# A change to a kernel

A Trainium2 kernel in raw Bass. Each change is traced through the code before it is run; then its result is given, and at the end why.

## The inputs

From the reference program:

~~~python
D_MODEL = 2048
BATCH = 1
SEQ = 512
DEPTH = 1
D_MIX = D_MODEL
D_ATTN = D_MIX // 2
D_CONV = D_MIX - D_ATTN
ATTN_HEAD_DIM = 64
ATTN_VALUE_DIM = 2 * ATTN_HEAD_DIM
N_ATTN_HEADS = D_ATTN // ATTN_VALUE_DIM
QK_COLS = N_ATTN_HEADS * 2 * ATTN_HEAD_DIM
V_COLS = N_ATTN_HEADS * ATTN_VALUE_DIM
GLU_COLS = 2 * D_CONV
D_IN_PROJ = 2 * QK_COLS + V_COLS + GLU_COLS
CONV_WIDTH = 31
QUERY_BLOCK = 128
REL_BUCKETS = 32
REL_MAX_EXACT = REL_BUCKETS // 2
REL_MAX_DISTANCE = 128
PEER_HEADS = 8
PEER_N_KEYS = 128
PEER_N_EXPERTS = PEER_N_KEYS * PEER_N_KEYS
PEER_KEY_DIM = 256
PEER_HALF_DIM = PEER_KEY_DIM // 2
PEER_TOPK = 16
PEER_TOKEN_BLOCK = 128
LN_EPS = 1e-5
DEEPNORM_ALPHA = (2.0 * DEPTH) ** 0.25
DEEPNORM_BETA = (8.0 * DEPTH) ** -0.25
kernel_name = "hybrid_diffattn_conformer_peer_deepnorm"
_drawn_inputs = setup_inputs
def setup_inputs(seed: int = 0) -> dict:
    key = jax.random.key(seed)
    ks = jax.random.split(key, 24)
    f32 = jnp.float32
    nrm = lambda k, shape: jax.random.normal(k, shape, f32)
    L = DEPTH
    return {
        "x": nrm(ks[0], (BATCH, SEQ, D_MODEL)),
        "w_in": nrm(ks[1], (L, D_MODEL, D_IN_PROJ)) * D_MODEL ** -0.5,
        "b_glu": 0.02 * nrm(ks[2], (L, GLU_COLS)),
        "conv_w": nrm(ks[3], (L, CONV_WIDTH, D_CONV)) * CONV_WIDTH ** -0.5,
        "conv_b": 0.02 * nrm(ks[4], (L, D_CONV)),
        "conv_ln_g": 1.0 + 0.02 * nrm(ks[5], (L, D_CONV)),
        "conv_ln_b": 0.02 * nrm(ks[6], (L, D_CONV)),
        "lambda_q1": 0.1 * nrm(ks[7], (L, ATTN_HEAD_DIM)),
        "lambda_k1": 0.1 * nrm(ks[8], (L, ATTN_HEAD_DIM)),
        "lambda_q2": 0.1 * nrm(ks[9], (L, ATTN_HEAD_DIM)),
        "lambda_k2": 0.1 * nrm(ks[10], (L, ATTN_HEAD_DIM)),
        "subln_g": 1.0 + 0.02 * nrm(ks[11], (L, ATTN_VALUE_DIM)),
        "rel_bias": 0.1 * nrm(ks[12], (REL_BUCKETS, N_ATTN_HEADS)),
        "w_out": nrm(ks[13], (L, D_MIX, D_MODEL)) * (D_MIX ** -0.5) * DEEPNORM_BETA,
        "ln1_g": 1.0 + 0.02 * nrm(ks[14], (L, D_MODEL)),
        "ln1_b": 0.02 * nrm(ks[15], (L, D_MODEL)),
        "peer_wq": nrm(ks[16], (L, D_MODEL, PEER_HEADS * PEER_KEY_DIM)) * D_MODEL ** -0.5,
        "peer_keys": nrm(ks[17], (L, PEER_HEADS, 2, PEER_N_KEYS, PEER_HALF_DIM)) * PEER_HALF_DIM ** -0.5,
        "peer_u": nrm(ks[18], (L, PEER_N_EXPERTS, D_MODEL)) * D_MODEL ** -0.5,
        "peer_v": nrm(ks[19], (L, PEER_N_EXPERTS, D_MODEL)) * DEEPNORM_BETA,
        "ln2_g": 1.0 + 0.02 * nrm(ks[20], (L, D_MODEL)),
        "ln2_b": 0.02 * nrm(ks[21], (L, D_MODEL)),
    }
def setup_inputs(seed=0):
    import zlib
    import numpy as np
    out = dict(_drawn_inputs(seed))
    spreads = {}
    factors = {'b_glu': 2.91,
     'conv_ln_g': 2.832,
     'conv_ln_b': 3.117,
     'lambda_q2': 3.453,
     'lambda_k2': 5.172,
     'ln2_g': 8.247,
     'ln2_b': 7.945,
     'lambda_q1': 3.561,
     'lambda_k1': 4.627,
     'subln_g': 2.932}
    for name, (base, spread) in spreads.items():
        noise = np.random.default_rng([zlib.crc32(name.encode()), seed]).standard_normal(out[name].shape)
        drawn = base * np.exp(spread * noise) if base else spread * noise
        out[name] = __import__('jax').numpy.asarray(drawn.astype(out[name].dtype))
    for name, factor in factors.items():
        out[name] = (out[name] * factor).astype(out[name].dtype)
    return out
~~~

## The kernel

This version passes the check below. Parts that the changes do not touch are left out, as marked.

~~~python
import math
from contextlib import ExitStack, contextmanager
import numpy as np
import concourse.bass as bass
from concourse import mybir
from concourse.alu_op_type import AluOpType as ALU
F32 = mybir.dt.float32
F32R = mybir.dt.float32r
BF16 = mybir.dt.bfloat16
U32 = mybir.dt.uint32
ACT = mybir.ActivationFunctionType
AX_X = mybir.AxisListType.X
P = 128
T = 512
TT = T // P
D = 2048
KT = D // P
CB = 512
HEADS = 8
DH = 64
DC = 1024
CT = DC // P
TAPS = 31
BUCKETS = 32
MAX_EXACT = BUCKETS // 2
MAX_DISTANCE = 128
PH = 8
NK = 128
TOPK = 16
HC = 2 * PH
EPS = 1e-5
ALPHA = 2.0 ** 0.25
LAMBDA_INIT = 0.8 - 0.6 * math.exp(-0.3 * 0)
MASKED = -1.0e30
TAKEN = -3.0e38
QK_COLS = HEADS * 2 * DH
V_COL0 = 2 * QK_COLS
GLU_COL0 = V_COL0 + HEADS * 2 * DH
PIECES = 4
LOADS = KT // PIECES
B_QK, B_V, B_OUT, B_WQ, BLOCKS = 4, 8, 10, 14, 18
GROUPS = NK // PIECES
ROUTE_CHUNKS = 6
GATE_CHUNKS = 4
QUADS = P // 4 // GATE_CHUNKS
STORE_CHUNKS = 4
AHEAD = TT * (ROUTE_CHUNKS + GATE_CHUNKS) + STORE_CHUNKS
AHEAD_GROUPS = AHEAD // PIECES
BV = 640
SPAN = T + P - 1
def bucket_ranges():
    out = [[] for _ in range(BUCKETS)]
    for n in range(T):
        b = n
        if n >= MAX_EXACT:
            b = MAX_EXACT + int(math.log(n / MAX_EXACT) / math.log(MAX_DISTANCE / MAX_EXACT) * (BUCKETS - MAX_EXACT))
            b = min(b, BUCKETS - 1)
        out[b].append(n)
    return [(o[0], o[-1]) if o else None for o in out]
class Steps:
    def __init__(self, eng, sem, start=0):
        self.eng, self.sem, self.total = eng, sem, start
    def __call__(self, ins):
        self.total = self.total + 1
        return ins.then_inc(self.sem, 1)
    def wait(self, behind=0):
        self.eng.wait_ge(self.sem, self.total - behind)
    @contextmanager
    def loop(self, start, end, per):
        before = self.total
        with self.eng.Fori(start, end) as i:
            self.total = before + (i - start) * per
            yield i
        self.total = before + (end - start) * per
def layer(nc, x, w_in, b_glu, conv_w, conv_b, conv_ln_g, conv_ln_b, lq1, lk1, lq2, lk2, subln_g,
          rel_bias, w_out, ln1_g, ln1_b, peer_wq, peer_keys, peer_u, peer_v, ln2_g, ln2_b, out):
    bias_rows = nc.dram_tensor("bias_rows", [HEADS, BV], F32, kind="Internal")
    gates = nc.dram_tensor("gates", [NK, NK, T], F32, kind="Internal")
    acts = nc.dram_tensor("acts", [NK, NK, T], F32, kind="Internal")
    scores_d = nc.dram_tensor("scores", [TT, P, HC * NK], F32, kind="Internal")
    resid = nc.dram_tensor("resid", [TT, P, D], F32, kind="Internal")
    top = [16512]
    def place(name, shape, dt, at=None):
        size = int(np.prod(shape[1:])) * {F32: 4, F32R: 4, BF16: 2, U32: 4}[dt]
        if at is None:
            at = top[0]
            top[0] += (size + 31) // 32 * 32
        return nc.alloc_sbuf_tensor_at(name, shape, dt, offset=at), at, at + size
    def fixed(name, shape, dt):
        return place(name, shape, dt)[0]
    actT = fixed("actT", [P, 2, KT, T], F32R)
    raw, RAW, _ = place("raw", [P, 2, PIECES, CB], F32)
    hl, HL, _ = place("hl", [P, PIECES, 2, CB], F32R)
# ... lines 94 to 112 left out
    X = top[0]
    END = 229344
    def region(name, shape, dt, at):
        h, _, end = place(name, shape, dt, at)
        assert end <= END, (name, end - END)
        return h, (end + 31) // 32 * 32
# ... lines 119 to 155 left out
    gbuf, e_ = region("gbuf", [P, NK, P], F32, X)
# ... lines 157 to 160 left out
    raw_v, e_ = region("raw_v", [P, 2, PIECES, CB], F32, X)
    gb2, _ = region("gb2", [P, 2, D], F32, X)
    hl_v, e_ = region("hl_v", [P, PIECES, 2, CB], F32R, e_)
# ... lines 164 to 168 left out
    with ctx:
        psum = ctx.enter_context(nc.psum_tensor("psum", [P, 8, CB], F32))
        def sem(name):
            return ctx.enter_context(nc.semaphore(name))
# ... lines 173 to 245 left out
        g_mm = sem("g_mm")
        g_ev = sem("g_ev")
        g_out = [sem(f"g_out{r}") for r in range(4)]
# ... lines 249 to 259 left out
        ut_lo = sem("ut_lo")
# ... lines 261 to 264 left out
        w_lo = sem("w_lo")
# ... lines 266 to 269 left out
        RT_STEPS = 136
        PARAMS = 11 * 16
        PRODUCTS = ((0, 0), (0, 1), (1, 0))
        def wait_bank(eng, b, c):
            if c < 3:
                eng.wait_ge(bank_done, b * 3 + (c + 1))
            else:
                eng.wait_ge(piece_used, b * KT + (KT + PIECES))
        block = ctx.enter_context(nc.Block())
        @block.sync
        def _(sp):
            for tt in range(TT):
                sp.dma_start(xrow[:, tt, :], x[0, tt * P:(tt + 1) * P, :]).then_inc(x_in[tt], 16)
            def load(n, slot, w, row, col, dst=raw):
                if not (isinstance(n, int) and n < 2):
                    sp.wait_ge(piece_lo, n * PIECES - PIECES)
                src = w[0, bass.ds(row, PIECES * P), bass.ds(col, CB)]
                sp.dma_start(dst[:, slot, :, :], src.rearrange("(j p) c -> p j c", p=P)).then_inc(raw_in[slot], 16)
            def load_block(b, w, col, r0=0):
                for r in range(r0, LOADS):
                    load(b * LOADS + r, r % 2, w, r * PIECES * P, col)
# ... lines 291 to 302 left out
            sp.wait_ge(bv_built, 1)
            sp.dma_start(bias_rows.ap(), bv[:, :]).then_inc(bias_out, 16)
            load_block(0, w_in, glu_col[0], 2)
            for b in range(1, B_QK):
                load_block(b, w_in, glu_col[b])
            sp.wait_ge(bias_out, 16)
            def load_bias(h, slot):
                sp.dma_start(bias_t[:, slot, :],
                             bass.AP(bias_rows, h * BV, [[1, P], [1, T]])).then_inc(bias_in[slot], 16)
# ... lines 312 to 326 left out
            sp.wait_ge(at_pv, HEADS * TT + 2)
            for n, v in enumerate((ln1_g, ln1_b)):
                sp.dma_start(gb1[:, n, :], bass.AP(v.tensor, v.offset, [[0, P], [1, D]])).then_inc(gb_in, 16)
            load_block(B_OUT, w_out, 0, 2)
# ... lines 331 to 336 left out
            for tt in range(TT):
                sp.wait_ge(acc_ok, tt + 1)
                sp.dma_start(resid.ap()[tt], acc[:, tt, :]).then_inc(res_st, 16)
            for tt in range(TT):
                sp.wait_ge(sc_ok, 4 * tt + 4)
                sp.dma_start(scores_d.ap()[tt], sc_all[:, tt, :]).then_inc(sc_st, 16)
            sp.wait_ge(sc_st, TT * 16)
            def load_scores(tt):
                sp.dma_start(sc[:, :, :].rearrange("p h n -> p (h n)"), scores_d.ap()[tt]).then_inc(sc_in, 16)
            def load_u(n, slot):
                if not (isinstance(n, int) and n < 2):
                    sp.wait_ge(ut_ps, n * 4 - 4)
                sp.dma_start(u_in[:, slot, :], peer_u[0, bass.ds(n * P, P), :]).then_inc(u_ld[slot], 16)
            def store_acts(n, slot):
                sp.wait_ge(gelu_ok, n + 3)
                sp.dma_start(acts.ap()[bass.ds(n, 1), :, :].rearrange("a j t -> j (a t)"), act_o[:, slot, :]
                             ).then_inc(act_st[slot], 16)
            def load_weights(m, c):
                sp.wait_ge(w_made, m + 1)
                sp.dma_start(gate_in[:, c, :], gates.ap()[bass.ds(m, 1), :, :].rearrange("a j t -> j (a t)")
                             ).then_inc(g_ld[c], 16)
                sp.wait_ge(w_lo, m + 1)
                sp.wait_ge(act_st[c % 2], (m - (c % 2)) * 8 + 32)
                sp.dma_start(act_in[:, c, :], acts.ap()[bass.ds(m, 1), :, :].rearrange("a j t -> j (a t)")
                             ).then_inc(act_ld[c], 16)
            def load_v(g, c):
                load((g + BLOCKS) * LOADS + c, c % 2, peer_v, g * (PIECES * P), c * CB, raw_v)
            for s in range(2):
                sp.sem_inc(act_st[s], 16)
            sp.wait_ge(piece_lo, BLOCKS * KT)
            load_u(0, 0)
            load_u(1, 1)
            load_scores(0)
            n0 = 0
            for tt in range(TT):
                with sp.Fori(0, ROUTE_CHUNKS // 2) as i:
                    for c in range(2):
                        load_u(i * 2 + (n0 + c + 2), c)
                        store_acts(i * 2 + (n0 + c), c)
                n0 += ROUTE_CHUNKS
                if tt + 1 < TT:
                    sp.wait_ge(rt, RT_STEPS * (tt + 1))
                    load_scores(tt + 1)
                with sp.Fori(0, GATE_CHUNKS // 2) as i:
                    for c in range(2):
                        load_u(i * 2 + (n0 + c + 2), c)
                        store_acts(i * 2 + (n0 + c), c)
                n0 += GATE_CHUNKS
                sp.wait_ge(g_ev, 32 * (tt + 1) + 2)
                for r in range(4):
                    i4 = slice(r * NK // 4, (r + 1) * NK // 4)
                    sp.dma_start(gates.ap().rearrange("i j t -> j i t")[:, i4, tt * P:(tt + 1) * P],
                                 gbuf[:, i4, :]).then_inc(g_out[r], 16)
            sp.wait_ge(g_mm, T + 8)
            for tt in range(TT):
                sp.dma_start(acc[:, tt, :], resid.ap()[tt]).then_inc(res_in, 16)
            with sp.Fori(0, STORE_CHUNKS // 2) as i:
                for c in range(2):
                    load_u(i * 2 + (n0 + c + 2), c)
                    store_acts(i * 2 + (n0 + c), c)
            n0 += STORE_CHUNKS
            assert n0 == AHEAD
            for r in range(4):
                sp.wait_ge(g_out[r], TT * 16)
            for c in range(4):
                load_weights(c, c)
            load_v(0, 0)
            load_v(0, 1)
            def group_loads(g, with_u, last_u, last):
                for c in range(4):
                    if c < 2:
                        load_v(g, c + 2)
                    elif not last:
                        load_v(g + 1, c - 2)
                    if not last:
                        load_weights(g * 4 + (4 + c), c)
                    n = g * 4 + (AHEAD + c)
                    if with_u:
                        if not (last_u and c >= 2):
                            load_u(n + 2, c % 2)
                        store_acts(n, c % 2)
            with sp.Fori(0, GROUPS - AHEAD_GROUPS - 1) as g:
                group_loads(g, True, False, False)
            group_loads(GROUPS - AHEAD_GROUPS - 1, True, True, False)
            with sp.Fori(GROUPS - AHEAD_GROUPS, GROUPS - 1) as g:
                group_loads(g, False, False, False)
            group_loads(GROUPS - 1, False, False, True)
            sp.wait_ge(piece_lo, (BLOCKS + GROUPS) * KT)
            for n, v in enumerate((ln2_g, ln2_b)):
                sp.dma_start(gb2[:, n, :], bass.AP(v.tensor, v.offset, [[0, P], [1, D]])).then_inc(ln2_in, 16)
            for tt in range(TT):
                sp.wait_ge(ln_y, TT + tt + 1)
                sp.dma_start(out[0, tt * P:(tt + 1) * P, :], acc[:, tt, :]).then_inc(y_out, 16)
            sp.wait_ge(y_out, TT * 16)
            for s in range(2):
                sp.wait_ge(act_st[s], NK // 2 * 16 + 16)
        @block.gpsimd
        def _(pool):
            nc.gpsimd.memset(ident[:, :], 0.0).then_inc(consts, 1)
            nc.gpsimd.memset(ones[:, :], 1.0).then_inc(consts, 1)
            nc.gpsimd.iota(iota_row[:, :], pattern=[[1, P]], base=0, channel_multiplier=0,
                           allow_small_or_imprecise_dtypes=True).then_inc(consts, 1)
            nc.gpsimd.iota(iota_top[:, :], pattern=[[1, TOPK]], base=0, channel_multiplier=0,
                           allow_small_or_imprecise_dtypes=True).then_inc(consts, 1)
            nc.gpsimd.memset(map_scale[:, :], DH ** -0.5).then_inc(consts, 1)
            pool.wait_ge(consts, 5)
            nc.gpsimd.affine_select(out=ident[:, :], in_=ident[:, :], compare_op=ALU.not_equal, fill=1.0,
                                    base=0, pattern=[[-1, P]], channel_multiplier=1).then_inc(consts, 1)
            nc.gpsimd.affine_select(out=map_scale[:, 0:1], in_=map_scale[:, 0:1], compare_op=ALU.is_gt, fill=0.0,
                                    base=DH, pattern=[[0, 1]], channel_multiplier=-1).then_inc(consts, 1)
            nc.gpsimd.affine_select(out=map_scale[:, 1:2], in_=map_scale[:, 1:2], compare_op=ALU.is_ge, fill=0.0,
                                    base=-DH, pattern=[[0, 1]], channel_multiplier=1).then_inc(consts, 1)
            pool.wait_ge(consts, 8)
            def lows(p, k0, k1, raw=raw, hl=hl):
                for k in range(k0, k1):
                    slot = k % PIECES
                    pool.wait_ge(piece_hi, p + (k + 1))
                    nc.gpsimd.tensor_tensor(hl[:, slot, 1, :], raw[:, k // PIECES % 2, slot, :],
                                            hl[:, slot, 0, :].bitcast(F32), ALU.subtract).then_inc(piece_lo, 1)
            lows(0, 0, PIECES)
            with pool.Fori(0, B_OUT) as b:
                lows(b * KT, PIECES, KT + PIECES)
            for ct in range(CT):
                pool.wait_ge(cl_hi, ct + 1)
                nc.gpsimd.tensor_tensor(actT[:, 1, CT + ct, :], conv_y[:, ct, :],
                                        actT[:, 0, CT + ct, :].bitcast(F32), ALU.subtract).then_inc(cl_lo, 1)
            pool.wait_ge(qk_ok, 4 * 4 + 8)
            with pool.Fori(0, HEADS) as h:
                pool.wait_ge(at_log, h * TT + 4)
                for m in range(2):
                    nc.gpsimd.tensor_tensor(qz[:, m, :], qk[:, bass.ds(h, 1), :].rearrange("p a t -> p (a t)"),
                                            bass.AP(map_scale, m, [[2, P], [0, T]]), ALU.mult).then_inc(qz_ok, 1)
            with pool.Fori(B_OUT, BLOCKS - 1) as b:
                lows(b * KT, PIECES, KT + PIECES)
            lows((BLOCKS - 1) * KT, PIECES, KT)
            def u_low(n, kq):
                pool.wait_ge(ut_raw, n * 4 + (kq + 3))
                nc.gpsimd.tensor_tensor(utT[:, kq, 1, :, :], ut_raw_s[:, kq % 2, :, :],
                                        utT[:, kq, 0, :, :].bitcast(F32), ALU.subtract).then_inc(ut_lo, 1)
            with pool.Fori(0, AHEAD) as n:
                for kq in range(4):
                    u_low(n, kq)
            def weight_lows(n, c):
                pool.wait_ge(w_hi, n + 1)
                nc.gpsimd.tensor_tensor(w_hl[:, c, 1, :], act_in[:, c, :], w_hl[:, c, 0, :].bitcast(F32),
                                        ALU.subtract).then_inc(w_lo, 1)
            pool.sem_inc(w_lo, 4)
            lows(BLOCKS * KT, 0, PIECES, raw_v, hl_v)
            for c in range(4):
                weight_lows(c, c)
            with pool.Fori(0, GROUPS - 1) as g:
                lows((g + BLOCKS) * KT, PIECES, KT + PIECES, raw_v, hl_v)
                for c in range(4):
                    weight_lows(g * 4 + (4 + c), c)
            lows((BLOCKS + GROUPS - 1) * KT, PIECES, KT, raw_v, hl_v)
        @block.scalar
        def _(act):
            def highs(p, load0, k0, k1, raw=raw, hl=hl):
                for k in range(k0, k1):
                    slot, rs = k % PIECES, k // PIECES % 2
                    if slot == 0:
                        act.wait_ge(raw_in[rs], load0 * 32 + 16 * (k // PIECES // 2 + 1))
                    act.wait_ge(piece_used, p + (k + 1))
                    nc.scalar.activation(hl[:, slot, 0, :], raw[:, rs, slot, :], ACT.Copy).then_inc(piece_hi, 1)
            def block_highs(b, k0=PIECES, k1=KT + PIECES, raw=raw, hl=hl):
                highs(b * KT, b, k0, k1, raw, hl)
            act.sem_inc(sig_ok, 4)
            act.sem_inc(at_o, 1)
            act.sem_inc(qk_ok, 8)
            act.sem_inc(qp_ok, 8)
            act.sem_inc(g_ev, 2)
            act.sem_inc(gelu_ok, 2)
            block_highs(0, 0, PIECES)
            act.wait_ge(chan_t, 1)
            nc.scalar.activation(chan[:, :, :], psum[:, 7, 0:CT * (TAPS + 5)].rearrange("p (c r) -> p c r", c=CT),
                                 ACT.Copy).then_inc(chan_ok, 1)
            def transposed_highs(base):
                for u in range(TT * 4):
                    tt, kq = u // 4, u % 4
                    act.wait_ge(tr_ps, base + u + 1)
                    nc.scalar.activation(actT[:, 0, 4 * kq:4 * kq + 4, tt * P:(tt + 1) * P],
                                         psum[:, u % 4, :].rearrange("p (k t) -> p k t", k=4),
                                         ACT.Copy).then_inc(tr_hi, 1)
# ... lines 520 to 523 left out
            with act.Fori(0, 2) as j:
                block_highs(j * 2)
                act.wait_ge(glu_ok, j * 4 + 4)
                for c in range(4):
                    wait_bank(act, j * 2, c)
                    nc.scalar.activation(sig[:, c, :], psum[:, c, :], ACT.Sigmoid,
                                         bias=chan[:, bass.ds(j * 4 + c, 1), TAPS + 4:TAPS + 5].rearrange("p a b -> p (a b)")
                                         ).then_inc(sig_ok, 1)
                block_highs(j * 2 + 1)
            with act.Fori(0, 2) as i:
                for half in range(2):
                    block_highs(i * 2 + (B_QK + half))
                    for c in range(4):
                        wait_bank(act, i * 2 + (B_QK + half), c)
# ... lines 538 to 544 left out
            for half in range(2):
                block_highs(B_V + half)
                if half == 0:
                    for c in range(4):
# ... lines 549 to 564 left out
            def exps(s, t):
                act.wait_ge(at_max, s + 1)
                for m in range(2):
                    e = ex[:, t % 2, m, 0:(t + 1) * P]
                    nc.scalar.activation(e, e, ACT.Exp, bias=neg_max[:, t % 2, m:m + 1],
                                         accum_out=esum[:, t % 2, m:m + 1]).then_inc(at_exp, 1)
            def keep_head(h):
                act.wait_ge(at_pv, h * TT + (TT + 2))
                act.wait_ge(at_o, h + 1)
                o = qk[:, bass.ds(h, 1), :].rearrange("p a t -> p (a t)")
                nc.scalar.activation(o, psum[:, 6, :], ACT.Copy)
                for t in range(TT):
                    last = nc.scalar.activation(junk[:, t, :], psum[:, 6, t * P:(t + 1) * P], ACT.Square,
                                                accum_out=ms[:, bass.ds(h * TT + t, 1)])
                last.then_inc(at_o, 1)
            def attention_heads(h, last):
                for k in range(2 * TT):
                    s, t = h * TT + k, k % TT
                    if not (last and k == 2 * TT - 1):
                        exps(s + 1, (t + 1) % TT)
                    act.wait_ge(at_tr, s + 2)
                    act.wait_ge(at_pv, s + 1)
                    nc.scalar.activation(pT[:, t % 2, 0:(t + 1) * P], psum[:, 4 + t % 2, 0:(t + 1) * P],
                                         ACT.Copy).then_inc(at_pt, 1)
                    if k == TT:
                        keep_head(h)
                keep_head(h + 1)
# ... lines 592 to 608 left out
            for r in range(4):
                act.wait_ge(keys_t, r + 1)
                nc.scalar.activation(keysT[:, 4 * r:4 * r + 4, :], psum[:, 4 + r, :].rearrange("p (k n) -> p k n", k=4),
                                     ACT.Copy).then_inc(keys_ok, 1)
            for b in range(B_WQ, BLOCKS):
                half = b % 2
                block_highs(b, PIECES, KT + PIECES if b + 1 < BLOCKS else KT)
                for c in range(4):
                    wait_bank(act, b, c)
                    nc.scalar.activation(qp[:, 4 * (b - B_WQ) + c, :], psum[:, 4 * half + c, :], ACT.Copy).then_inc(qp_ok, 1)
            act.wait_ge(res_st, TT * 16)
            for tt in range(TT):
                for r in range(4):
                    act.wait_ge(sc_ps, 4 * tt + r + 1)
                    nc.scalar.activation(sc_all[:, tt, 4 * r * NK:4 * (r + 1) * NK],
                                         psum[:, 4 * (tt % 2) + r, :], ACT.Copy).then_inc(sc_ok, 1)
            def u_high(n, kq, keep_raw):
                squares = psum[:, 4 + kq % 2, :].rearrange("p (k e) -> p k e", k=4)
                act.wait_ge(ut_ps, n * 4 + (kq + 1))
                act.wait_ge(ut_used, n * 4 + (kq + 1))
                nc.scalar.activation(utT[:, kq, 0, :, :], squares, ACT.Copy).then_inc(ut_hi, 1)
                if keep_raw:
                    act.wait_ge(ut_lo, n * 4 + (kq + 1))
                    nc.scalar.activation(ut_raw_s[:, kq % 2, :, :], squares, ACT.Copy).then_inc(ut_raw, 1)
            def gelu(n, c):
                act.wait_ge(ut_used, n * 4 + 8)
                act.wait_ge(act_st[c % 2], (n - (c % 2)) * 8 + 16)
                nc.scalar.activation(act_o[:, c % 2, :], psum[:, 6 + c % 2, :], ACT.Gelu).then_inc(gelu_ok, 1)
            def weight_highs(m, c):
                act.wait_ge(w_made, m + 5)
                if not (isinstance(m, int) and m < 4):
                    act.wait_ge(piece_used, m * 4 - 3 * c + (BLOCKS * KT - 16 + 12 + 1 + PIECES))
                nc.scalar.activation(w_hl[:, c, 0, :], act_in[:, c, :], ACT.Copy).then_inc(w_hi, 1)
            def keep_gates(quad, tt, b):
                act.wait_ge(g_mm, quad * 4 + (tt * P + 12))
                nc.scalar.activation(gbuf[:, :, bass.ds(quad * 4, 4)].rearrange("p i t -> p t i"),
                                     psum[:, b, :].rearrange("p (t i) -> p t i", t=4), ACT.Copy).then_inc(g_ev, 1)
            u_high(0, 0, True)
            u_high(0, 1, True)
            def plain_chunks(n0, count, last):
                def pair(i, end):
                    for c in range(2):
                        n = i * 2 + (n0 + c)
                        u_high(n, 2, True)
                        u_high(n, 3, True)
                        for kq in range(2):
                            u_high(n + 1, kq, not (end and c))
                        gelu(n, c)
                if last:
                    with act.Fori(0, count // 2 - 1) as i:
                        pair(i, False)
                    pair(count // 2 - 1, True)
                else:
                    with act.Fori(0, count // 2) as i:
                        pair(i, False)
            n0 = 0
            for tt in range(TT):
                plain_chunks(n0, ROUTE_CHUNKS - 2, False)
                act.wait_ge(rt, RT_STEPS * tt + 123)
                nc.scalar.activation(ij[:, 2, :], ij[:, 2, :], ACT.Exp).then_inc(g_exp, 1)
                plain_chunks(n0 + ROUTE_CHUNKS - 2, 2, False)
                n0 += ROUTE_CHUNKS
                if tt:
                    for r in range(4):
                        act.wait_ge(g_out[r], 16 * tt)
                with act.Fori(0, GATE_CHUNKS // 2) as i:
                    for c in range(2):
                        n = i * 2 + (n0 + c)
                        for part in range(4):
                            for b in range(2):
                                keep_gates(i * (2 * QUADS) + (c * QUADS + 2 * part + b), tt, b)
                            if part < 2:
                                u_high(n, 2 + part, True)
                            if part == 2:
                                gelu(n, c)
                        u_high(n + 1, 0, True)
                        u_high(n + 1, 1, True)
                n0 += GATE_CHUNKS
            plain_chunks(n0, STORE_CHUNKS, True)
            for r in range(4):
                act.wait_ge(g_out[r], TT * 16)
            block_highs(BLOCKS, 0, PIECES, raw_v, hl_v)
            for c in range(4):
                weight_highs(c, c)
            def expert_group(g, with_u, last_u):
                for c in range(4):
                    n = g * 4 + (AHEAD + c)
                    k0 = PIECES * c
                    if c:
                        block_highs(g + BLOCKS, k0, k0 + 1, raw_v, hl_v)
                    if with_u:
                        u_high(n, 2, False)
                    if c:
                        block_highs(g + BLOCKS, k0 + 1, k0 + 2, raw_v, hl_v)
                    if with_u:
                        u_high(n, 3, False)
                    if c:
                        block_highs(g + BLOCKS, k0 + 2, k0 + 4, raw_v, hl_v)
                    if with_u:
                        if not (last_u and c == 3):
                            u_high(n + 1, 0, False)
                            u_high(n + 1, 1, False)
                        gelu(n, c)
                block_highs(g + BLOCKS, KT, KT + PIECES, raw_v, hl_v)
                for c in range(4):
                    weight_highs(g * 4 + (4 + c), c)
            with act.Fori(0, GROUPS - AHEAD_GROUPS - 1) as g:
                expert_group(g, True, False)
            expert_group(GROUPS - AHEAD_GROUPS - 1, True, True)
            with act.Fori(GROUPS - AHEAD_GROUPS, GROUPS - 1) as g:
                expert_group(g, False, False)
            block_highs(BLOCKS + GROUPS - 1, PIECES, KT, raw_v, hl_v)
            act.wait_ge(ln_stat, 40)
            nc.scalar.activation(ln_rstd[:, :, :], ln_mv[:, :, 1:2], ACT.Sqrt, bias=EPS).then_inc(ln_std, 1)
        @block.tensor
        def _(pe):
            pe.sem_inc(piece_used, PIECES)
            pe.sem_inc(at_tr, 1)
            pe.sem_inc(at_pv, 2)
            pe.sem_inc(at_log, 4)
            pe.sem_inc(g_mm, 8)
            pe.sem_inc(ut_used, 4)
            pe.wait_ge(consts, 8)
            pe.wait_ge(par_in, PARAMS)
# ... lines 733 to 736 left out
            def transposes(base, src, ready):
                for u in range(TT * 4):
                    tt, kq = u // 4, u % 4
                    if kq == 0:
                        ready(tt)
                    if base + u >= 4:
                        pe.wait_ge(tr_lo, base + u - 3)
                    for kk in range(4):
                        last = nc.tensor.transpose(psum[:, u % 4, kk * P:(kk + 1) * P],
                                                   src[:, tt, (4 * kq + kk) * P:(4 * kq + kk + 1) * P], ident[:, :])
                    last.then_inc(tr_ps, 1)
            transposes(0, xrow, lambda tt: pe.wait_ge(x_in[tt], 16))
            def column_block(b, first_bank, weights_stationary):
                for k in range(KT):
                    slot = k % PIECES
                    pe.wait_ge(piece_lo, b * KT + (k + 1))
                    for c in range(4):
                        for n, (wi, ai) in enumerate(PRODUCTS):
                            w = hl[:, slot, wi, :]
                            a = actT[:, ai, k, :]
                            if weights_stationary:
                                lhsT, rhs = w[:, c * P:(c + 1) * P], a
                            else:
                                lhsT, rhs = a[:, c * P:(c + 1) * P], w
                            last = nc.tensor.matmul(psum[:, first_bank + c, :], lhsT, rhs,
                                                    start=(k == 0 and n == 0), stop=(k == KT - 1 and n == 2))
                        if k == KT - 1 and c < 3:
                            last.then_inc(bank_done, 1)
                    last.then_inc(piece_used, 1)
# ... lines 766 to 792 left out
            def logits(h, s, t):
                if t == 0:
                    pe.wait_ge(qz_ok, h * 2 + 2)
                pe.wait_ge(at_add, s)
                for m in range(2):
                    last = nc.tensor.matmul(psum[:, 2 * (t % 2) + m, 0:(t + 1) * P], qz[:, m, t * P:(t + 1) * P],
                                            qk[:, bass.ds(h + HEADS, 1), 0:(t + 1) * P].rearrange("p a t -> p (a t)"),
                                            start=True, stop=True)
                last.then_inc(at_log, 1)
            def values(h, s, t):
                pe.wait_ge(at_pt, s + 1)
                if t == 0:
                    pe.wait_ge(at_o, h + 1)
                for j in range(t + 1):
                    last = nc.tensor.matmul(psum[:, 6, t * P:(t + 1) * P], pT[:, t % 2, j * P:(j + 1) * P],
                                            vN[:, j, bass.ds(h * P, P)], start=j == 0, stop=j == t)
                last.then_inc(at_pv, 1)
# ... lines 810 to 864 left out
            def pick_transposes(tt):
                pe.wait_ge(rt, RT_STEPS * tt + 135)
                for n in range(3):
                    last = nc.tensor.transpose(psum[:, 2, n * P:(n + 1) * P], ij[:, n, :], ident[:, :])
                last.then_inc(pick_t, 1)
            def gate_tables(quad, tt, b):
                pe.wait_ge(hot_ok, quad + (tt * 32 + 1))
                pe.wait_ge(g_ev, quad + (tt * 32 + 1))
                for t in range(4):
                    nc.tensor.matmul(psum[:, b, t * P:(t + 1) * P], hot[:, b, 0, t, :], hot[:, b, 1, t, :],
                                     start=True, stop=True).then_inc(g_mm, 1)
            def u_transposes(n, c, kq, freed=ut_raw):
                if kq == 0:
                    pe.wait_ge(u_ld[c % 2], n_loads(n, c))
                pe.wait_ge(freed, n * 4 + (kq + 1))
                for kk in range(4):
                    last = nc.tensor.transpose(psum[:, 4 + kq % 2, kk * P:(kk + 1) * P],
                                               u_in[:, c % 2, (4 * kq + kk) * P:(4 * kq + kk + 1) * P], ident[:, :])
                last.then_inc(ut_ps, 1)
            def n_loads(n, c):
                return (n - (c % 2)) * 8 + 16
            def u_products(n, c, kq):
                pe.wait_ge(ut_lo, n * 4 + (kq + 3))
                if kq == 0:
                    pe.wait_ge(gelu_ok, n + 1)
                for kk in range(4):
                    for m, (ui, ai) in enumerate(PRODUCTS):
                        last = nc.tensor.matmul(psum[:, 6 + c % 2, :], utT[:, kq, ui, kk, :], actT[:, ai, 4 * kq + kk, :],
                                                start=(kq == 0 and kk == 0 and m == 0),
                                                stop=(kq == 3 and kk == 3 and m == 2))
                last.then_inc(ut_used, 1)
            def u_chunk(n, c, last=False, tables=None, freed=ut_raw, freed_next=ut_raw):
                u_products(n, c, 0)
                if tables:
                    tables(0)
                u_transposes(n, c, 2, freed)
                u_products(n, c, 1)
                if tables:
                    tables(1)
                u_transposes(n, c, 3, freed)
                u_products(n, c, 2)
                if tables:
                    tables(2)
                u_products(n, c, 3)
                if tables:
                    tables(3)
                if not last:
                    u_transposes(n + 1, (c + 1) % 4, 0, freed_next)
                    u_transposes(n + 1, (c + 1) % 4, 1, freed_next)
            def v_stage(g, c):
                for j in range(PIECES):
                    pe.wait_ge(piece_lo, (g + BLOCKS) * KT + (c * PIECES + j + 1))
                    if c == 0:
                        pe.wait_ge(w_lo, g * 4 + (j + 5))
                    for tt in range(TT):
                        if j == 0:
                            pe.wait_ge(v_added, (g * 4 + c) * 4 + (tt + 1))
                        for m, (wi, vi) in enumerate(PRODUCTS):
                            last = nc.tensor.matmul(psum[:, tt, :], w_hl[:, j, wi, tt * P:(tt + 1) * P], hl_v[:, j, vi, :],
                                                    start=(j == 0 and m == 0), stop=(j == PIECES - 1 and m == 2))
                        if j == PIECES - 1 and tt < TT - 1:
                            last.then_inc(v_ready, 1)
                    last.then_inc(piece_used, 1)
            u_transposes(0, 0, 0)
            u_transposes(0, 0, 1)
            n0 = 0
            for tt in range(TT):
                with pe.Fori(0, ROUTE_CHUNKS // 2) as i:
                    for c in range(2):
                        u_chunk(i * 2 + (n0 + c), c)
                n0 += ROUTE_CHUNKS
                pick_transposes(tt)
                with pe.Fori(0, GATE_CHUNKS // 2) as i:
                    for c in range(2):
                        def tables(part):
                            for b in range(2):
                                gate_tables(i * (2 * QUADS) + (c * QUADS + 2 * part + b), tt, b)
                        u_chunk(i * 2 + (n0 + c), c, tables=tables)
                n0 += GATE_CHUNKS
            with pe.Fori(0, STORE_CHUNKS // 2) as i:
                for c in range(2):
                    u_chunk(i * 2 + (n0 + c), c)
            with pe.Fori(0, GROUPS - AHEAD_GROUPS - 1) as g:
                for c in range(4):
                    u_chunk(g * 4 + (AHEAD + c), c, freed=ut_lo, freed_next=ut_lo)
                    v_stage(g, c)
            g = GROUPS - AHEAD_GROUPS - 1
            for c in range(4):
                u_chunk(g * 4 + AHEAD + c, c, last=c == 3, freed=ut_lo, freed_next=ut_lo)
                v_stage(g, c)
            with pe.Fori(GROUPS - AHEAD_GROUPS, GROUPS) as g:
# ... lines 956 to 958 left out
        def _(dve):
            dve.sem_inc(glu_ok, 4)
            dve.sem_inc(conv_step, 1)
            dve.sem_inc(out_ok, 8)
            dve.sem_inc(ut_lo, 2)
            dve.sem_inc(ut_raw, 2)
            dve.sem_inc(w_made, 4)
            dve.sem_inc(v_added, 4)
            dve.wait_ge(par_in, PARAMS)
            nc.vector.memset(bv[:, 0:P - 1], MASKED)
            nc.vector.tensor_copy(bv[:, P - 1:P - 1 + MAX_EXACT], rel_t[:, 0:MAX_EXACT])
            for b, span in enumerate(bucket_ranges()):
                if b >= MAX_EXACT and span:
                    n = span[1] - span[0] + 1
# ... lines 973 to 977 left out
            nc.vector.reduce_sum(lam_s[:, :], lam_pr[:, :, :], AX_X).then_inc(lam_step, 1)
            nc.vector.tensor_scalar(sub_g[:, :], sub_g[:, :], 1.0 - LAMBDA_INIT, None, ALU.mult)
            def transposed_lows(base):
                for u in range(TT * 4):
                    tt, kq = u // 4, u % 4
                    at = (slice(None), slice(4 * kq, 4 * kq + 4), slice(tt * P, (tt + 1) * P))
                    dve.wait_ge(tr_hi, base + u + 1)
                    nc.vector.tensor_tensor(actT[:, 1, at[1], at[2]], psum[:, u % 4, :].rearrange("p (k t) -> p k t", k=4),
                                            actT[:, 0, at[1], at[2]].bitcast(F32), ALU.subtract).then_inc(tr_lo, 1)
# ... lines 987 to 990 left out
            dve.wait_ge(lam_step, 3)
            nc.vector.tensor_scalar(neg_lam[:, :], neg_lam[:, :], -LAMBDA_INIT, None, ALU.add).then_inc(lam_step, 1)
            dve.wait_ge(lam_step, 4)
            dve.wait_ge(chan_ok, 1)
# ... lines 995 to 1026 left out
            def add_bias(i, s, t, slot):
                n = (t + 1) * P
                if t == 0:
                    dve.wait_ge(bias_in[slot], i * 16 + 16)
                dve.wait_ge(at_log, s + 5)
                if not (isinstance(s, int) and s == 0):
                    dve.wait_ge(at_tr, s)
                row = bass.AP(bias_t, slot * T + n - 1, [[2 * T, P], [0, 2], [-1, n]])
                nc.vector.tensor_tensor(ex[:, t % 2, :, 0:n], psum[:, 2 * (t % 2):2 * (t % 2) + 2, 0:n], row,
                                        ALU.add).then_inc(at_add, 1)
            def maxima(s, t):
                dve.wait_ge(at_add, s + 1)
                nc.vector.tensor_reduce(neg_max[:, t % 2, :], ex[:, t % 2, :, 0:(t + 1) * P], AX_X, ALU.max,
                                        negate=True).then_inc(at_max, 1)
# ... lines 1041 to 1068 left out
            def head_scale(h):
                o = qk[:, h, :].rearrange("p (t d) -> p t d", t=TT)
                r = bass.AP(ms, h * TT, [[HEADS * TT, P], [1, TT], [0, P]])
                nc.vector.tensor_tensor(o, o, r, ALU.mult).then_inc(fin_n, 1)
# ... lines 1073 to 1126 left out
            def route_tile(tt):
                dve.wait_ge(sc_in, tt * 16 + 16)
                top16(sc, sc2, top_v, top_i, HC)
                route.wait()
                first = bass.AP(top_v, 0, [[HC * TOPK, P], [2 * TOPK, PH], [1, TOPK], [0, TOPK]])
                second = bass.AP(top_v, TOPK, [[HC * TOPK, P], [2 * TOPK, PH], [0, TOPK], [1, TOPK]])
                route(nc.vector.tensor_tensor(cand[:, :, :].rearrange("p h (a b) -> p h a b", a=TOPK), first, second, ALU.add))
                route.wait()
                top16(cand, spare3, best_v, best_c, PH)
# ... lines 1136 to 1138 left out
                route(nc.vector.tensor_tensor(ij[:, 2, :].rearrange("p (h k) -> p h k", h=PH), best_v[:, :, :], head_max,
                                              ALU.subtract))
                route(nc.vector.tensor_scalar(pick_u[:, 0, :, :], best_c[:, :, :], 4, None, ALU.logical_shift_right))
                route(nc.vector.tensor_scalar(pick_u[:, 1, :, :], best_c[:, :, :], 15, None, ALU.bitwise_and))
                route.wait()
                route(nc.vector.tensor_copy(pick_f[:, :, :, :], pick_u[:, :, :, :]))
# ... lines 1145 to 1163 left out
            def hot_rows(quad, tt, b):
                dve.wait_ge(g_mm, quad * 4 + (tt * P + 4))
                i_row = bass.AP(iota_row, 0, [[P, P], [0, 4], [1, P]])
                j_of = bass.AP(picks, quad * 4 + P, [[3 * P, P], [1, 4], [0, P]])
                nc.vector.tensor_tensor(hot[:, b, 0, :, :], i_row, j_of, ALU.is_equal)
                for t in range(4):
                    at = bass.ds(quad * 4 + t, 1)
                    last = nc.vector.tensor_scalar(hot[:, b, 1, t, :], iota_row[:, :], picks[:, 0, at], picks[:, 2, at],
                                                   ALU.is_equal, ALU.mult)
                last.then_inc(hot_ok, 1)
            for tt in range(TT):
                route_tile(tt)
                assert route.total == RT_STEPS * (tt + 1)
                route.wait()
                with dve.Fori(0, P // 8) as i:
                    for b in range(2):
                        hot_rows(i * 2 + b, tt, b)
            def u_low(n, kq):
                dve.wait_ge(ut_hi, n * 4 + (kq + 1))
                nc.vector.tensor_tensor(utT[:, kq, 1, :, :], psum[:, 4 + kq % 2, :].rearrange("p (k e) -> p k e", k=4),
                                        utT[:, kq, 0, :, :].bitcast(F32), ALU.subtract).then_inc(ut_lo, 1)
            def gate(m, c):
                dve.wait_ge(act_ld[c], m * 4 + (16 - 4 * c))
                dve.wait_ge(g_ld[c], m * 4 + (16 - 4 * c))
                nc.vector.tensor_tensor(act_in[:, c, :], act_in[:, c, :], gate_in[:, c, :], ALU.mult).then_inc(w_made, 1)
            def accumulate(g, c):
                for tt in range(TT):
                    v = g * 4 + c
                    if tt < TT - 1:
                        dve.wait_ge(v_ready, v * 3 + (tt + 1))
                    else:
                        dve.wait_ge(piece_used, v * PIECES + (BLOCKS * KT + 2 * PIECES))
                    a = acc[:, tt, c * CB:(c + 1) * CB]
                    nc.vector.tensor_tensor(a, a, psum[:, tt, :], ALU.add).then_inc(v_added, 1)
            u_low(AHEAD, 0)
            u_low(AHEAD, 1)
            for c in range(4):
                gate(c, c)
            dve.wait_ge(res_in, TT * 16)
            def expert_group(g, with_u, last_u):
                for c in range(4):
                    n = g * 4 + (AHEAD + c)
                    if with_u:
                        u_low(n, 2)
                        u_low(n, 3)
                        if not (last_u and c == 3):
                            u_low(n + 1, 0)
                            u_low(n + 1, 1)
                    gate(g * 4 + (4 + c), c)
                    accumulate(g, c)
            with dve.Fori(0, GROUPS - AHEAD_GROUPS - 1) as g:
                expert_group(g, True, False)
            expert_group(GROUPS - AHEAD_GROUPS - 1, True, True)
# ... lines 1217 to 1224 left out
_INS = ["x", "w_in", "b_glu", "conv_w", "conv_b", "conv_ln_g", "conv_ln_b", "lambda_q1", "lambda_k1", "lambda_q2",
        "lambda_k2", "subln_g", "rel_bias", "w_out", "ln1_g", "ln1_b", "peer_wq", "peer_keys", "peer_u", "peer_v",
        "ln2_g", "ln2_b"]
def kernel(**inputs):
# ... lines 1229 to 1232 left out
    for name in _INS:
        a = np.ascontiguousarray(inputs[name])
        arrays[f"in_{name}"] = a
        args.append(nc.dram_tensor(f"in_{name}", a.shape, mybir.dt.from_np(a.dtype), kind="ExternalInput").ap())
    out = nc.dram_tensor("out", (1, T, D), F32, kind="ExternalOutput").ap()
    layer(nc, *args, out)
    result = run_bass_kernel_spmd(nc, [arrays], core_ids=[0])
    return result.results[0]["out"]
~~~

## The check

Each version is built for the chip and then run in the instruction-level simulator with its race detector on. The run must end, and the outputs must be finite and agree with the reference within bounds. A version can fail by a data race, a semaphore race, a deadlock, NaN or inf, wrong values, a read of memory that it has not written, or a refusal by the build. The simulator fills memory that was never written with NaN and refuses most reads of bytes that still belong to an earlier tile.

## Change 1, to the kernel above

~~~diff
--- before.py
+++ after.py
@@ -43,7 +43,7 @@
 ROUTE_CHUNKS = 6
 GATE_CHUNKS = 4
 QUADS = P // 4 // GATE_CHUNKS
-STORE_CHUNKS = 4
+STORE_CHUNKS = 8
 AHEAD = TT * (ROUTE_CHUNKS + GATE_CHUNKS) + STORE_CHUNKS
 AHEAD_GROUPS = AHEAD // PIECES
 BV = 640
@@ -367,41 +367,45 @@
             load_u(0, 0)
             load_u(1, 1)
             load_scores(0)
-            n0 = 0
-            for tt in range(TT):
-                with sp.Fori(0, ROUTE_CHUNKS // 2) as i:
+            def chunk_io(n0, count, stored=None):
+                first = 0
+                if stored is not None:
+                    first = 4
+                    sp.wait_ge(g_ev, 32 * (stored + 1) + 2)
+                    for n, r in enumerate((0, 3, 1, 2)):
+                        load_u(n0 + n + 2, n % 2)
+                        i4 = slice(r * NK // 4, (r + 1) * NK // 4)
+                        sp.dma_start(gates.ap().rearrange("i j t -> j i t")[:, i4, stored * P:(stored + 1) * P],
+                                     gbuf[:, i4, :]).then_inc(g_out[r], 16)
+                        store_acts(n0 + n, n % 2)
+                if first == count:
+                    return
+                with sp.Fori(first // 2, count // 2) as i:
                     for c in range(2):
                         load_u(i * 2 + (n0 + c + 2), c)
                         store_acts(i * 2 + (n0 + c), c)
+            n0 = 0
+            for tt in range(TT):
+                chunk_io(n0, ROUTE_CHUNKS, tt - 1 if tt else None)
                 n0 += ROUTE_CHUNKS
                 if tt + 1 < TT:
                     sp.wait_ge(rt, RT_STEPS * (tt + 1))
                     load_scores(tt + 1)
-                with sp.Fori(0, GATE_CHUNKS // 2) as i:
-                    for c in range(2):
-                        load_u(i * 2 + (n0 + c + 2), c)
-                        store_acts(i * 2 + (n0 + c), c)
+                chunk_io(n0, GATE_CHUNKS)
                 n0 += GATE_CHUNKS
-                sp.wait_ge(g_ev, 32 * (tt + 1) + 2)
-                for r in range(4):
-                    i4 = slice(r * NK // 4, (r + 1) * NK // 4)
-                    sp.dma_start(gates.ap().rearrange("i j t -> j i t")[:, i4, tt * P:(tt + 1) * P],
-                                 gbuf[:, i4, :]).then_inc(g_out[r], 16)
-            sp.wait_ge(g_mm, T + 8)
+            chunk_io(n0, 4, TT - 1)
+            sp.wait_ge(g_out[0], TT * 16)
+            load_v(0, 0)
+            load_v(0, 1)
+            sp.wait_ge(g_out[3], TT * 16)
+            for c in range(4):
+                load_weights(c, c)
             for tt in range(TT):
                 sp.dma_start(acc[:, tt, :], resid.ap()[tt]).then_inc(res_in, 16)
-            with sp.Fori(0, STORE_CHUNKS // 2) as i:
-                for c in range(2):
-                    load_u(i * 2 + (n0 + c + 2), c)
-                    store_acts(i * 2 + (n0 + c), c)
-            n0 += STORE_CHUNKS
-            assert n0 == AHEAD
-            for r in range(4):
+            chunk_io(n0 + 4, STORE_CHUNKS - 4)
+            assert n0 + STORE_CHUNKS == AHEAD
+            for r in range(1, 3):
                 sp.wait_ge(g_out[r], TT * 16)
-            for c in range(4):
-                load_weights(c, c)
-            load_v(0, 0)
-            load_v(0, 1)
             def group_loads(g, with_u, last_u, last):
                 for c in range(4):
                     if c < 2:
@@ -485,8 +489,9 @@
             for c in range(4):
                 weight_lows(c, c)
             with pool.Fori(0, GROUPS - 1) as g:
-                lows((g + BLOCKS) * KT, PIECES, KT + PIECES, raw_v, hl_v)
+                lows((g + BLOCKS) * KT, PIECES, KT, raw_v, hl_v)
                 for c in range(4):
+                    lows((g + BLOCKS) * KT, KT + c, KT + c + 1, raw_v, hl_v)
                     weight_lows(g * 4 + (4 + c), c)
             lows((BLOCKS + GROUPS - 1) * KT, PIECES, KT, raw_v, hl_v)
         @block.scalar
@@ -677,17 +682,13 @@
                         for part in range(4):
                             for b in range(2):
                                 keep_gates(i * (2 * QUADS) + (c * QUADS + 2 * part + b), tt, b)
-                            if part < 2:
-                                u_high(n, 2 + part, True)
-                            if part == 2:
-                                gelu(n, c)
-                        u_high(n + 1, 0, True)
-                        u_high(n + 1, 1, True)
+                            u_high(n + part // 2, (2 + part) % 4, True)
+                        gelu(n, c)
                 n0 += GATE_CHUNKS
             plain_chunks(n0, STORE_CHUNKS, True)
-            for r in range(4):
-                act.wait_ge(g_out[r], TT * 16)
+            act.wait_ge(g_out[1], TT * 16)
             block_highs(BLOCKS, 0, PIECES, raw_v, hl_v)
+            act.wait_ge(g_out[2], TT * 16)
             for c in range(4):
                 weight_highs(c, c)
             def expert_group(g, with_u, last_u):
@@ -709,8 +710,8 @@
                             u_high(n + 1, 0, False)
                             u_high(n + 1, 1, False)
                         gelu(n, c)
-                block_highs(g + BLOCKS, KT, KT + PIECES, raw_v, hl_v)
                 for c in range(4):
+                    block_highs(g + BLOCKS, KT + c, KT + c + 1, raw_v, hl_v)
                     weight_highs(g * 4 + (4 + c), c)
             with act.Fori(0, GROUPS - AHEAD_GROUPS - 1) as g:
                 expert_group(g, True, False)
@@ -905,11 +906,12 @@
                 u_products(n, c, 2)
                 if tables:
                     tables(2)
+                if not last:
+                    u_transposes(n + 1, (c + 1) % 4, 0, freed_next)
                 u_products(n, c, 3)
                 if tables:
                     tables(3)
                 if not last:
-                    u_transposes(n + 1, (c + 1) % 4, 0, freed_next)
                     u_transposes(n + 1, (c + 1) % 4, 1, freed_next)
             def v_stage(g, c):
                 for j in range(PIECES):
@@ -1195,6 +1197,7 @@
                         dve.wait_ge(piece_used, v * PIECES + (BLOCKS * KT + 2 * PIECES))
                     a = acc[:, tt, c * CB:(c + 1) * CB]
                     nc.vector.tensor_tensor(a, a, psum[:, tt, :], ALU.add).then_inc(v_added, 1)
+            dve.wait_ge(ut_lo, AHEAD * 4 + 2)
             u_low(AHEAD, 0)
             u_low(AHEAD, 1)
             for c in range(4):
~~~

### Trace

1. The diff, hunk by hunk.
   - (a) `STORE_CHUNKS` goes from 4 to 8. `AHEAD` = 4*10+8 = 48 and `AHEAD_GROUPS` = 12.
   - (b) SP gets `chunk_io`. It spreads the four `gates` stores of a tile (order 0, 3, 1, 2; `gbuf`, `g_out`) over the next tile's first four chunks. `wait_ge(g_mm, T + 8)` goes. `load_v(0, 0)`, `load_v(0, 1)` and the four `load_weights` move before the last four chunks' loads, where the `acc` reload already stood.
   - (c) Pool: `lows` for k = 16..19 interleave with `weight_lows` (`piece_lo`, `w_lo`).
   - (d) ACT gate chunks: `u_high(n + part // 2, (2 + part) % 4, True)` after each part, then `gelu`.
   - (e) ACT: the `g_out` waits before the first expert work are cut to [1], then [2].
   - (f) ACT: `block_highs` for k = 16..19 interleave with `weight_highs`.
   - (g) PE: `u_transposes(n + 1, ..., 0)` moves before `u_products(n, c, 3)` (bank 4).
   - (h) DVE: new `dve.wait_ge(ut_lo, AHEAD * 4 + 2)`.

2. (a) Chunks run 0..47. The expert loop with u work has 32-12-1 = 19 trips, then one peeled group, g = 19, whose last chunk is 19*4+48+3 = 127. The remaining groups are 20..31. The count closes at 128 chunks.

3. (b), first stored tile. `chunk_io(10, 6, 0)` begins with `wait_ge(g_ev, 34)`. Can chunk 9 finish its gate tables with SP parked there? `chunk_io(6, 4)` issued `load_u` for 8..11, so `trans(10,0)` has its input. `load_u(11)` needs `ut_ps` 40, which is chunk 9's fourth transpose. `store_acts(9)` needs `gelu_ok` 12 = 2+10, which is gelu 9. `g_ev` starts at 2 and gets 32 increments, giving 34. No circle here. Then `n` = 0..3 issues loads 12..15 and stores 10..13, and the Fori from 2 to 3 does loads 16, 17 and stores 14, 15.

4. Can ACT overwrite `gbuf` during these later stores? Before the gate loop of tile tt, ACT waits `g_out[r]` at 16*tt for all four r. That line closes it, and the stores are issued during chunks 10..13, before the gate chunks that need them.

5. Removed `g_mm` wait. Does the `acc` reload lose its order behind the gate matmuls? `chunk_io(40, 4, 3)` waits `g_ev` 130. The last `keep_gates` waits `g_mm` 31*4+3*128+12 = 520 = T+8. The order comes through ACT instead.

6. (d) and (g) in a gate chunk n. PE runs products 0, tables 0, trans(n,2), products 1, tables 1, trans(n,3), products 2, tables 2, trans(n+1,0), products 3, tables 3, trans(n+1,1). ACT needs them in the order tables 0, (n,2), tables 1, (n,3), tables 2, (n+1,0), tables 3, (n+1,1), gelu. The two orders agree. Is bank 4 free for trans(n+1,0)? It waits `ut_raw` 4n+5 = 2+4n+3, the raw copy of (n,2), after the high copy on ACT. Bank 5: 4n+6 is the raw copy of (n,3). Overwriting `utT[:, 0]` needs `ut_used` 4n+5 = 4+4n+1, which is products(n,0). All are met.

7. (h) Handover. With trans(48,0) before products(47,3), DVE's first low could have added to `ut_lo` beside Pool's last ones. The new wait asks for 194 = 2+192, all of Pool's lows. Pool's lows do not need DVE's, so this wait is sound in itself. In the groups, trans(n+1,0) waits `ut_lo` 4n+5, which products(n,2) already waited for.

8. The moved loads in (b), by value. After `chunk_io(40, 4, 3)` the loads issued reach u chunk 45. `wait_ge(g_out[0], 64)` is reachable, since four tiles each add 16. `load_v(0, 0)` is load 72 and asks `piece_lo` 284; `load_v(0, 1)` asks 288. The earlier `wait_ge(piece_lo, BLOCKS * KT)` gave 288. `g_out[3]` at 64 is reachable too.

9. `load_weights(0, 0)` waits `w_made` >= 1; DVE's opening `sem_inc(w_made, 4)` gives it. It starts the `gate_in` DMA, whose `gates` rows 0..3 lie in quarter 0, complete by `g_out[0]`. Next comes `sp.wait_ge(w_lo, m + 1)`, so `w_lo` >= 1. Who raises `w_lo`? The opening `sem_inc` lists of ACT, PE and DVE do not name it. Pool has `pool.sem_inc(w_lo, 4)`, and after it only `weight_lows` increments. That `sem_inc` stands after `with pool.Fori(0, AHEAD) as n: ... u_low(n, kq)`, and the diff does not move it.

10. Can Pool get through that loop while SP is parked? The last trip is n = 47, kq = 3: `pool.wait_ge(ut_raw, 194)`. That needs ACT's raw copy of (47,3), which waits `ut_ps` 192, PE's transposes of chunk 47. PE first waits `u_ld[1]` >= (47-1)*8+16 = 384, so 24 loads in slot 1, chunk 47 among them. Chunks 46 and 47 are loaded only in `chunk_io(n0 + 4, STORE_CHUNKS - 4)` = `chunk_io(44, 4)`, which SP issues after `load_weights`. Chunk 46 is already missing: `u_ld[0]` stops at 23*16 = 368 while 384 is asked.

11. Might the `sem_inc` run early? It is a sequencer instruction, and the Trainium skill's page on PSUM says such a one waits only for the dispatch of earlier engine instructions. That does not let it pass the loop's own unmet waits for chunk 46, which come before it in Pool's stream. The circle is SP at `w_lo` >= 1, Pool at `ut_raw` for chunk 46, ACT at `ut_ps`, PE at `u_ld[0]`, and the load behind SP's wait. In the old order all loads through `AHEAD` + 1 came before `load_weights`, so Pool could finish.

12. Remaining places. (e) `raw_v` is 16 KiB at X, exactly `gbuf` quarter 0, and `hl_v` the next 16 KiB, quarter 1, matching the waits on [0] and [1]. The lines placing `w_hl`, `act_in` and `gate_in` are left out, so waits [2] and [3] cannot be checked. (c) and (f) interleave alike: `weight_highs` for c waits `piece_used` 4g+c-derived values of m*4-3c = 16g+16+c, plus 289+4-4. That is 16g+305+c, or 16*(g+18)+17+c. With the initial 4 this is piece 13+c of group g, last stage, made by PE from data already lowered (k = 12..15). The `block_highs` for k = 16+c waits the same count, 16*(g+18)+17+c. No circle there.

13. Forecast: nothing earlier in the printed lines fails. Every schedule reaches `load_weights(0, 0)`, where SP waits for a `w_lo` that Pool gives only after u chunks that SP has yet to load. The run should stop in a deadlock. The unseen placement of the expert buffers is only a possible second fault.

Verdict before the run: it deadlocks (chance of passing: 3 in 100).

### Result

The version deadlocked.

~~~text
DeadlockException: Deadlock detected!
simulate(): machine quiescent with 6 timeline(s) still parked — deadlock:
  Core 0: ACT waits for PE, PE waits for SP, SP waits for PL, PL waits for ACT.
  The program has branches, so an instruction said to be still to come may never run.
  Core 0: ACT is stuck at I-4797 (EventSemaphore, just before kernel.py:634): ut_ps (Sem200) is 184 and must be >= 185. PE I-10646 (Matmult, kernel.py:882) adds 1 on each pass of its loop, and PE is stuck in that loop at I-15372; 37 more instructions would add to it.
  Core 0: PE is stuck at I-15372 (FusedRegOps, just before kernel.py:882): u_ld0 (Sem194) is 368 and must be >= 384. SP I-931 (DMACopy, kernel.py:349) would add 16, but comes 19 instructions after I-890, where SP is stuck; 3 more instructions would add to it.
  Core 0: SP is stuck at I-890 (EventSemaphore, just before kernel.py:360): w_lo (Sem208) is 0 and must be >= 1. PL I-1616 (EventSemaphore, just before kernel.py:458) would add 4, but comes 9 instructions after I-1601, where PL is stuck; 8 more instructions would add to it.
  Core 0: PL is stuck at I-1601 (TensorTensor, kernel.py:478): ut_raw (Sem202) is 186 and must be >= 187. ACT I-4741 (Activation, kernel.py:637) adds 1 on each pass of its loop, and ACT is stuck in that loop at I-4797; 13 more instructions would add to it.
  Core 0: DVE is stuck at I-14420 (EventSemaphore, just before kernel.py:1185): ut_lo (Sem203) is 186 and must be >= 194. PL I-1601 (TensorTensor, kernel.py:478) adds 1 on each pass of its loop, and PL is stuck in that loop at I-1601; 35 more instructions would add to it.
~~~

## Trying a fix

Steps 9 to 11 found this fault. The message confirms it: SP needs `w_lo` >= 1, Pool's opening `sem_inc` is unreached, and PE sees `u_ld0` 368 of 384. The credit must precede Pool's `AHEAD` loop, which leaves the early weight loads in place; `g_out` guards their bytes.

~~~diff
--- before.py
+++ after.py
@@ -478,4 +478,5 @@
                 nc.gpsimd.tensor_tensor(utT[:, kq, 1, :, :], ut_raw_s[:, kq % 2, :, :],
                                         utT[:, kq, 0, :, :].bitcast(F32), ALU.subtract).then_inc(ut_lo, 1)
+            pool.sem_inc(w_lo, 4)
             with pool.Fori(0, AHEAD) as n:
                 for kq in range(4):
@@ -485,5 +486,4 @@
                 nc.gpsimd.tensor_tensor(w_hl[:, c, 1, :], act_in[:, c, :], w_hl[:, c, 0, :].bitcast(F32),
                                         ALU.subtract).then_inc(w_lo, 1)
-            pool.sem_inc(w_lo, 4)
             lows(BLOCKS * KT, 0, PIECES, raw_v, hl_v)
             for c in range(4):
~~~

SP now finds `w_lo` at 4 for all four first `load_weights`, then issues u chunks 46 to 49, so Pool's loop can end. The total of `w_lo` is unchanged, so later waits keep their counts. The loads now really overlap the last u chunks. That is safe if `act_in` and `gate_in` fill quarter 3 of `gbuf`, as their likely sizes suggest. The interleaved group tail, never yet run, remains the smaller risk. Chance of passing: 85 in 100.

The patched version passed the check.

The run confirms that freeing Pool's four credits ends the circle and that the interleaved group tail passes with it; the patched version was not run on a chip. The patch cures the fault and gives up no overlap or part of the change. "must precede" is too strong: placing `load_weights` after `chunk_io(n0 + 4, STORE_CHUNKS - 4)` would also open the circle, at the cost of the early weight loads. "`g_out` guards their bytes" guesses at the left-out placement of `act_in` and `gate_in`.

## Why change 1 failed

The rule comes from the code: a credit never arrives when it stands behind a wait that needs work which the credit's own waiter issues only after its wait. The four credits stand for no work, so giving them earlier removes the circle rather than hiding it. The printed instruction streams form the same circle on a chip, so it would hang there too (not run).

The trace in hindsight. The trace's forecast was right, and by the true cause: steps 9 and 10 decided it and hold.

Step 7's wait for 194 shows up only as a parked bystander. Step 12 left the placement of `w_hl`, `act_in` and `gate_in` open because those lines are left out. The patched version keeps the same reduced `g_out` waits and passes with the race detector on, which settles that doubt for the simulator only.

To carry over. When a wait is moved earlier on one queue, find the instructions that bring its semaphore to the count it asks for, and list every wait ahead of each of them on its own queue. Check that none of those waits needs, directly or through other queues, work which the moved wait now holds back.
